# A change to a kernel

A Trainium2 kernel in raw Bass. Each change is traced through the code before it is run; then its result is given, and at the end why.

## The inputs

From the reference program:

~~~python
D_MODEL = 1024
BATCH = 1
SEQ = 1024
DEPTH = 1
DEC_BATCH = 8
DEC_SEQ = 1
PAST_LEN = 8192
PAGE_SIZE = 128
GLA_HEADS = 4
GLA_DV = D_MODEL // GLA_HEADS
GLA_DK = GLA_DV // 2
GLA_GATE_RANK = 16
GLA_TAU = 16.0
GLA_QK = GLA_HEADS * GLA_DK
GLA_V = GLA_HEADS * GLA_DV
ML_HEADS = 4
ML_DH = D_MODEL // ML_HEADS
ML_W = ML_HEADS * ML_DH
CONV_W = 4
CHUNK = 64
PEER_HEADS = 8
PEER_DQ = 256
N_KEYS = 128
N_EXPERTS = N_KEYS * N_KEYS
PEER_TOPK = 16
TOKEN_BLOCK = 256
EPS = 1e-6
SPLITS = (GLA_QK, GLA_QK, GLA_V, GLA_V, GLA_GATE_RANK,
          ML_W, ML_W, ML_W, ML_HEADS, ML_HEADS, ML_W,
          D_MODEL, D_MODEL)
N_IN = (2 * GLA_QK + 2 * GLA_V + GLA_GATE_RANK + 4 * ML_W + 2 * ML_HEADS + 2 * D_MODEL)
kernel_name = "gla_mlstm_peer_hybrid_step"
_drawn_inputs = setup_inputs
def setup_inputs(seed: int = 0) -> dict:
    key = jax.random.key(seed)
    ks = jax.random.split(key, 24)
    nrm = jax.random.normal
    f32 = jnp.float32
    d = D_MODEL
    inp = {}
    inp['x_prompt'] = nrm(ks[0], (BATCH, SEQ, d), f32)
    inp['x_sample'] = nrm(ks[1], (DEC_BATCH, DEC_SEQ, d), f32)
    inp['state_gla'] = 0.3 * nrm(ks[2], (DEPTH, DEC_BATCH, GLA_HEADS, GLA_DK, GLA_DV), f32)
    inp['state_mlstm_c'] = 0.3 * nrm(ks[3], (DEPTH, DEC_BATCH, ML_HEADS, ML_DH, ML_DH), f32)
    inp['state_mlstm_n'] = 0.3 * nrm(ks[4], (DEPTH, DEC_BATCH, ML_HEADS, ML_DH), f32)
    inp['state_mlstm_m'] = nrm(ks[5], (DEPTH, DEC_BATCH, ML_HEADS), f32)
    inp['state_conv'] = nrm(ks[6], (DEPTH, DEC_BATCH, CONV_W - 1, 2 * ML_W), f32)
    inp['norm1_g'] = 1.0 + 0.02 * nrm(ks[7], (DEPTH, d), f32)
    inp['w_in'] = nrm(ks[8], (DEPTH, d, N_IN), f32) * d ** -0.5
    inp['gla_w2'] = nrm(ks[9], (DEPTH, GLA_GATE_RANK, GLA_QK), f32) * GLA_GATE_RANK ** -0.5
    inp['gla_b2'] = 0.1 * nrm(ks[10], (DEPTH, GLA_QK), f32)
    inp['gla_norm_g'] = 1.0 + 0.02 * nrm(ks[11], (DEPTH, GLA_V), f32)
    inp['conv_w'] = nrm(ks[12], (DEPTH, CONV_W, 2 * ML_W), f32) * CONV_W ** -0.5
    inp['conv_b'] = 0.02 * nrm(ks[13], (DEPTH, 2 * ML_W), f32)
    inp['ml_i_b'] = 0.1 * nrm(ks[14], (DEPTH, ML_HEADS), f32)
    inp['ml_f_b'] = (jnp.linspace(3.0, 6.0, ML_HEADS, dtype=f32)[None, :]
                     + 0.1 * nrm(ks[15], (DEPTH, ML_HEADS), f32))
    inp['ml_norm_g'] = 1.0 + 0.02 * nrm(ks[16], (DEPTH, ML_W), f32)
    inp['w_out'] = nrm(ks[17], (DEPTH, d, d), f32) * d ** -0.5
    inp['norm2_g'] = 1.0 + 0.02 * nrm(ks[18], (DEPTH, d), f32)
    inp['peer_wq'] = nrm(ks[19], (DEPTH, d, PEER_HEADS * PEER_DQ), f32) * d ** -0.5
    inp['peer_subkeys'] = nrm(ks[20], (DEPTH, 2, N_KEYS, PEER_DQ // 2), f32) * (PEER_DQ // 2) ** -0.5
    inp['peer_u'] = nrm(ks[21], (DEPTH, N_EXPERTS, d), f32) * d ** -0.5
    inp['peer_v'] = nrm(ks[22], (DEPTH, N_EXPERTS, d), f32) * PEER_HEADS ** -0.5
    inp['final_g'] = 1.0 + 0.02 * nrm(ks[23], (d,), f32)
    return inp
def setup_inputs(seed=0):
    import zlib
    import numpy as np
    out = dict(_drawn_inputs(seed))
    spreads = {}
    factors = {'gla_norm_g': 43.977, 'ml_norm_g': 48.198, 'final_g': 24.081, 'norm2_g': 13.971}
    for name, (base, spread) in spreads.items():
        noise = np.random.default_rng([zlib.crc32(name.encode()), seed]).standard_normal(out[name].shape)
        drawn = base * np.exp(spread * noise) if base else spread * noise
        out[name] = jnp.asarray(drawn.astype(out[name].dtype))
    for name, factor in factors.items():
        out[name] = (out[name] * factor).astype(out[name].dtype)
    return out
~~~

## The kernel

This version passes the check below. Parts that the changes do not touch are left out, as marked.

~~~python
from contextlib import ExitStack
import concourse.bass as bass
from concourse import mybir
F32 = mybir.dt.float32
U32 = mybir.dt.uint32
I32 = mybir.dt.int32
ALU = mybir.AluOpType
ACT = mybir.ActivationFunctionType
AX_X = mybir.AxisListType.X
P = 128
D = 1024
T = 1024
NS = 8
# ... lines 14 to 17 left out
CHUNKS = T // P
TAU = 16.0
EPS = 1e-6
CONV = 4
MLW = 1024
# ... lines 23 to 26 left out
PH = 8
NK = 128
TOPK = 16
SLOTS = PH * TOPK
# ... lines 31 to 33 left out
class Chain:
    def __init__(self, eng, sem, per_step=0, mark=None):
        self.eng, self.sem, self.per_step, self.mark = eng, sem, per_step, mark
        self.base, self.count = 0, 0
    def step(self, n):
# ... lines 39 to 56 left out
    for turn in range(3):
        chain(eng.tensor_scalar(u, y, v, y, ALU.mult, ALU.mult))
        chain(eng.tensor_scalar(u, u, -0.5, 1.5, ALU.mult, ALU.add))
        last = eng.tensor_scalar(y, y, u, None, ALU.mult)
# ... lines 61 to 67 left out
    for turn in range(3):
# ... lines 69 to 71 left out
        last = eng.tensor_tensor(y, y, u, ALU.mult)
# ... lines 73 to 75 left out
def norm1_and_gates(nc, io, res):
    used = []
    with ExitStack() as ctx:
        def sb(name, shape, dt=F32):
            return ctx.enter_context(nc.sbuf_tensor("a_" + name, shape, dt))
        def psum(name, shape):
            return ctx.enter_context(nc.psum_tensor("a_" + name, shape, F32))
        def sem(name):
            used.append(nc.alloc_semaphore(name=name))
            return used[-1]
        x = sb("x", [P, 2, D])
        squares = sb("squares", [P, D])
# ... lines 88 to 111 left out
        rows = sb("rows", [P, P])
# ... lines 113 to 121 left out
        squares_done = sem("a_squares_done")
# ... lines 123 to 143 left out
        w_in = io["w_in"].rearrange("(k p) n -> p k n", p=P)
# ... lines 145 to 155 left out
        def _(pool):
            ident, mask = res["ident"], res["upper"]
            nc.gpsimd.memset(ident[:], 0.0).then_inc(ident_done, 1)
# ... lines 159 to 174 left out
        def _(sp):
# ... lines 176 to 178 left out
            sp.dma_start(w_lr[:], w_in[:, :, C_LR:C_LR + RANK]).then_inc(params_loaded, 16)
            sp.dma_start(w_if[:], w_in[:, :, C_BI:C_BI + 2 * HEADS]).then_inc(params_loaded, 16)
# ... lines 181 to 212 left out
        def _(act):
# ... lines 214 to 218 left out
            def square(chunk):
                n, b, r, turn = chunk
                act.wait_ge(x_loaded[b], 16 * (turn + 1))
                nc.scalar.activation(squares[0:r, :], x[0:r, b, :], ACT.Square,
                                     accum_out=stat[0:r, b, 0:1]).then_inc(squares_done, 1)
# ... lines 224 to 261 left out
        def _(pe):
            ident = res["ident"]
# ... lines 264 to 274 left out
            def gates(chunk, ahead):
# ... lines 276 to 292 left out
                nc.tensor.transpose(rT_ps[0:w, :], rows[:, 0:w], ident[:]).then_inc(rT_done, 1)
            chunks(pe, transpose_x, gates)
        @block.vector
        def _(dve):
# ... lines 297 to 305 left out
            def root(chunk):
                n, b, w, turn = chunk
                norm_chain.step(n)
                dve.wait_ge(squares_done, done(n + 1))
                rsqrt_mean(norm_chain, nc.vector, stat[0:w, b], D).then_inc(rstd_done, 1)
# ... lines 311 to 377 left out
GROUPS = (((C_AQ, DK), (C_AK, DK), (C_AV, DV)), ((C_BQ, DV), (C_BK, DV)), ((C_AG, DV), (C_GA, DV)),
          ((C_BO, DV), (C_GB, DV)), ((C_BV, DV),))
NG = len(GROUPS)
WIDTH = [sum(w for _, w in g) for g in GROUPS]
SUB = 32
NSUB = P // SUB
# ... lines 384 to 399 left out
def mixer(nc, io, res):
    with ExitStack() as ctx:
        def sb(name, shape, dt=F32):
            return ctx.enter_context(nc.sbuf_tensor("b_" + name, shape, dt))
        def psum(name, shape):
            return ctx.enter_context(nc.psum_tensor("b_" + name, shape, F32))
        def sem(name):
            sems.append(nc.alloc_semaphore(name=name))
            return sems[-1]
# ... lines 409 to 433 left out
        cbuf = sb("cbuf", [P, 2, 4, CONV - 1 + P])
# ... lines 435 to 481 left out
        pj = [psum(f"pj{i}", [P, 512]) for i in range(2)]
# ... lines 483 to 497 left out
        proj_done = [sem(f"b_proj_done{g}") for g in range(NG)]
        evac_done = [sem(f"b_evac_done{g}") for g in range(NG)]
        exp_done = [sem(f"b_exp_done{g}") for g in range(NG)]
# ... lines 501 to 512 left out
        y_done = sem("b_y_done")
# ... lines 514 to 518 left out
        squares_done = sem("b_squares_done")
# ... lines 520 to 527 left out
        s_proj_done = [sem(f"b_s_proj_done{g}") for g in range(NG)]
        s_evac_done = [sem(f"b_s_evac_done{g}") for g in range(NG)]
# ... lines 530 to 570 left out
        def _(sp):
# ... lines 572 to 585 left out
            def step(h, c, b, ahead):
                n = h * C0 + c
                if ahead:
                    sp.wait_ge(proj_done[NG - 1], done(n + 1))
# ... lines 590 to 601 left out
            def load_sample(h):
                for a in range(2):
                    cols = bass.ds(a * MLW + h * DV, DV)
                    to = slice(a * DV, (a + 1) * DV)
                    sp.dma_start(s_hist[:, :, to], io["state_conv"][:, :, cols]).then_inc(s_loaded, 16)
                    sp.dma_start(s_taps[:, 0:CONV, to], io["conv_w"][:, cols].partition_broadcast(NS))\
                        .then_inc(s_loaded, 16)
                    sp.dma_start(s_taps[:, CONV, to], io["conv_b"][cols].partition_broadcast(NS)).then_inc(s_loaded, 16)
# ... lines 610 to 622 left out
            def store_sample(h):
# ... lines 624 to 633 left out
                for a in range(2):
                    cols = bass.ds(a * MLW + h * DV, DV)
                    to = slice(a * DV, (a + 1) * DV)
                    sp.dma_start(io["s_conv"][:, 0:CONV - 2, cols], s_hist[:, 1:, to]).then_inc(s_stored, 16)
                    sp.dma_start(io["s_conv"][:, CONV - 2, cols], s_bqk[:, to]).then_inc(s_stored, 16)
            def load_head(h):
                sp.wait_ge(proj_done[NG - 1], done(h * C0))
# ... lines 641 to 675 left out
        def _(pe):
            ident = res["ident"]
# ... lines 678 to 695 left out
            def step(h, c, b, turn, turn1, first_head=None, next_head=None):
# ... lines 697 to 813 left out
        def _(act):
# ... lines 815 to 827 left out
            def evacuate(g, n, b, turn):
                act.wait_ge(proj_done[g], done(n + 1))
                if g == 0:
                    act.wait_ge(s3_done, done(n - 1))
                    nc.scalar.activation(qkv[:, b, :], pj[0][:], ACT.Copy).then_inc(evac_done[0], 1)
                elif g == 1:
                    act.wait_ge(t1_done, done(n - 1))
                    nc.scalar.activation(bqk[:, b, :], pj[1][:], ACT.Copy).then_inc(evac_done[1], 1)
                elif g == 2:
                    act.wait_ge(evac_done[2], done(n))
                    logistic(0, n, eA[:], pj[0][:]).then_inc(exp_done[2], 1)
                elif g == 3:
                    act.wait_ge(gateB_done, done(n))
                    logistic(1, n, eB[:], pj[1][:]).then_inc(evac_done[3], 1)
                else:
                    act.wait_ge(s3_done, done(n))
                    nc.scalar.activation(v1[:, 0:DV], pj[0][:, 0:DV], ACT.Copy).then_inc(evac_done[4], 1)
            def step(h, c, b, turn, ahead):
# ... lines 846 to 859 left out
                act.wait_ge(y_done, done(n + 1))
# ... lines 861 to 875 left out
                nc.scalar.activation(sq[:, 1, :], num[:, 0:DV], ACT.Square, scale=den[:, 2:3], accum_out=stat[:, 0, 1:2])\
                    .then_inc(squares_done, 1)
# ... lines 878 to 885 left out
            with act.Fori(0, HEADS) as h:
                turn = h * (C0 // 2)
                act.wait_ge(s_proj_done[0], done(h + 1))
                nc.scalar.activation(s_qkv[:], pj[0][0:NS, :], ACT.Copy).then_inc(s_evac_done[0], 1)
                act.wait_ge(s_proj_done[1], done(h + 1))
                act.wait_ge(s_stored, 128 * h + 128)
                nc.scalar.activation(s_bqk[:], pj[1][0:NS, :], ACT.Copy).then_inc(s_evac_done[1], 1)
# ... lines 893 to 896 left out
                nc.scalar.activation(s_eA, pj[0][0:NS, :], ACT.Exp, scale=-1.0).then_inc(s_exp_done, 1)
                act.wait_ge(s_proj_done[3], done(h + 1))
                act.wait_ge(gateB_done, done(h * C0))
                nc.scalar.activation(s_eB, pj[1][0:NS, :], ACT.Exp, scale=-1.0).then_inc(s_evac_done[3], 1)
                act.wait_ge(s_proj_done[4], done(h + 1))
                nc.scalar.activation(s_v[:], pj[0][0:NS, 0:DV], ACT.Copy).then_inc(s_evac_done[4], 1)
# ... lines 903 to 919 left out
        def _(dve):
            ident = res["ident"]
# ... lines 922 to 935 left out
            def gate_a(n, h, b):
# ... lines 937 to 940 left out
                nc.vector.tensor_tensor(gateA[:, b, :], pj[0][:, 0:DV], gtmp[:], ALU.mult).then_inc(evac_done[2], 1)
# ... lines 942 to 952 left out
            def step(h, c, b, turn, ahead):
# ... lines 954 to 972 left out
                nc.vector.tensor_copy(cbuf[:, b, :, 0:CONV - 1], cbuf[:, 1 - b, :, P:]).then_inc(cbuf_done, 1)
# ... lines 974 to 990 left out
                last.then_inc(y_done, 1)
# ... lines 992 to 1015 left out
                dve.wait_ge(squares_done, done(n + 1))
# ... lines 1017 to 1120 left out
            with dve.Fori(0, HEADS) as h:
# ... lines 1122 to 1138 left out
                with dve.Fori(0, C0 // 2 - 1) as j:
                    step(h, 2 * j, 0, turn + j, True)
                    step(h, 2 * j + 1, 1, turn + j, True)
                step(h, C0 - 2, 0, turn + C0 // 2 - 1, True)
                step(h, C0 - 1, 1, turn + C0 // 2 - 1, False)
    nc.clear_and_free_semaphores(sems)
    nc.all_engine_barrier()
# ... lines 1146 to 1156 stand in the diff
        eng.wait_ge(sem, count)
def place(m):
    return m // C1, C0 + m % C1, m % 2
COST = {"out": 3.6, "norm2": 4.5, "hT": 2.4, "q": 3.6, "qT": 0.8, "sc": 0.8, "best": 2.4, "sums": 2.2, "pick": 2.6,
        "softmax": 1.0, "idxT": 0.5, "p": 3.6, "gate": 2.0, "pre": 2.5, "t1": 1.5, "powers": 1.2, "conv": 1.0,
        "kq": 1.8, "tap": 1.2, "ev": 0.7, "y": 1.2, "ey": 0.7, "qk": 3.0, "s2": 3.0, "s2e": 1.2, "att": 1.5, "s3": 3.2,
        "num": 1.3, "squares2": 1.0, "cst": 1.3, "mix": 4.5, "s4": 0.8, "mT": 0.5, "pause": 30.0}
def begin_items(n):
    order = [("tile_in", n, 0)] + [("search_in", n, 0)] if n in (0, C0) else [("tile_in", n, 0)]
    if n == C0:
        order += [("pause", n, 0)]
    return order + [("out", n, k) for k in range(4)] + [("norm2", n, 0), ("x2_out", n, 0)]
def search_items(n, after_head, ending):
    order = [("hT", n, 0)]
# ... lines 1171 to 1187 left out
    return order
def prepare_items(n, ending=()):
# ... lines 1190 to 1197 stand in the diff
            order += [("gate", 0, g)]
    order += [("chunk_in", 2, 0)]
    for m in range(STEPS):
        x = m + 1
        def project(g):
            if x == STEPS:
                return []
            more = [("w_in", x // C1 + 1, g)] if x % C1 == C1 - 1 and x + 1 < STEPS else []
            if g == NG - 1 and x + 2 < STEPS:
                more += [("chunk_in", x + 2, 0)]
            return [("p", x, 2 * g), ("p", x, 2 * g + 1)] + more
        def ahead(*items):
# ... lines 1210 to 1219 stand in the diff
        order += [("mix", m, 0)] + ahead(("ev", x, 3)) + [("s4", m, 0)] + ahead(("ev", x, 4))
        order += [("mT", m, 0), ("mix_out", m, 0)]
        if m + 2 < STEPS:
            order += [("gates_in", m + 2, 0)]
        if last:
            order += [("state_out", m // C1, 0)]
            if m + 1 < STEPS:
                order += [("state_in", m // C1 + 1, 0)]
        order += ahead(("gate", x, 3))
        if x < STEPS and x % C1 == C1 - 1 and x + 1 < STEPS:
            order += [("gain_in", x // C1 + 1, 0)]
    return order
# ... lines 1232 to 1251 stand in the diff
                slot.append(("v", i, o))
            k = o + V_LAG if i >= 0 else o + EARLY
            if i + 1 < CHUNKS and k < SLOTS:
                slot.append(("u", i + 1, k))
            slots.append(slot)
        lead = [[("u", i + 2, k)] for k in range(V_LAG)] if i + 2 < CHUNKS else [[]] * V_LAG
        n = i + 1
        ends = []
# ... lines 1260 to 1271 stand in the diff
def merged_schedule():
    def early_rows(hd):
# ... lines 1274 to 1277 left out
    order = with_rows_in(begin_items(0), 0) + search_items(0, early_rows, [])
# ... lines 1279 to 1284 left out
    spans = [(with_rows_in(chain(range(1, C0)), 1), SLOTS - 64, 2 * SLOTS - 20),
             (mixer_items(), 2 * SLOTS - 20, C0 * SLOTS - 64),
# ... lines 1287 to 1292 left out
    for items, lo, hi in spans:
        cost = [COST.get(what, 0.0) for what, n, k in items]
        done_cost, total = 0.0, sum(cost)
# ... lines 1296 to 1304 left out
def merged(nc, io, res):
    with ExitStack() as ctx:
        def sb(name, shape, dt=F32):
            return ctx.enter_context(nc.sbuf_tensor("c_" + name, shape, dt))
        def psum(name, shape):
            return ctx.enter_context(nc.psum_tensor("c_" + name, shape, F32))
        def sem(name):
            return ctx.enter_context(nc.semaphore("c_" + name))
        weights = res["weights"]
        extra = sb("extra", [P, EXTRA])
# ... lines 1315 to 1354 left out
        cbuf = take(4 * (CONV - 1 + P)).rearrange("p (k t) -> p k t", k=4)
# ... lines 1356 to 1365 left out
        statB = take(8).rearrange("p (a b) -> p a b", a=4)
        comb = take(1)
# ... lines 1368 to 1375 stand in the diff
        yt = sb("yt", [P, D])
        Z = sb("Z", [P, ZT * SUB + SUB])
# ... lines 1378 to 1396 left out
        fstat = sb("fstat", [P, 4])
# ... lines 1398 to 1403 left out
        pj = [psum(f"pj{i}", [P, 512]) for i in range(2)]
# ... lines 1405 to 1407 left out
        acc = [psum(f"acc{i}", [P, 512]) for i in range(2)]
        pk = psum("pk", [P, 512])
# ... lines 1410 to 1414 left out
        x_loaded = sem("x_loaded")
        x2_stored = sem("x2_stored")
# ... lines 1417 to 1422 stand in the diff
        zeros_done = sem("zeros_done")
# ... lines 1424 to 1429 left out
        hT_copied = sem("hT_copied")
# ... lines 1431 to 1442 left out
        v_loaded = [sem(f"v_loaded{i}") for i in range(RV)]
        u_used = sem("u_used")
        v_used = sem("v_used")
# ... lines 1446 to 1448 left out
        fill_done = sem("fill_done")
        gelu_s_done = sem("gelu_s_done")
        w_sel_done = sem("w_sel_done")
        residual_done = sem("residual_done")
        squares_done = sem("squares_done")
        y_done = sem("y_done")
        y_stored = sem("y_stored")
# ... lines 1456 to 1464 left out
        w_loaded = [sem(f"w_loaded{g_}") for g_ in range(NG)]
# ... lines 1466 to 1471 stand in the diff
        proj_done = [sem(f"proj_done{g_}") for g_ in range(NG)]
        evac_done = [sem(f"evac_done{g_}") for g_ in range(NG)]
# ... lines 1474 to 1486 left out
        yconv_done = sem("yconv_done")
# ... lines 1488 to 1499 left out
        ident = res["ident"]
        order = merged_schedule()
        u_turn = {(n, k): at for at, (what, n, k) in
                  enumerate([item for item in order if item[0] in ("u", "us")])}
        v_turn = {(n, k): at for at, (what, n, k) in
                  enumerate([item for item in order if item[0] in ("v", "vs")])}
        f_turn = {n: at for at, (what, n, k) in enumerate([item for item in order if item[0] == "final"])}
        def rows_of(n):
            return P if n < CHUNKS else NS
# ... lines 1509 to 1514 left out
        def _(sp):
            def search_in(n):
                if n:
                    sp.wait_ge(mT_done, STEPS)
                    sp.wait_ge(mix_stored, 16 * STEPS)
# ... lines 1520 to 1523 left out
                else:
                    for c in range(2):
                        sp.dma_start(vb[:, c, 0:DK], io["peer_subkeys"][c]).then_inc(keys_loaded, 16)
                    sp.dma_start(fg[:], io["final_g"].partition_broadcast(P)).then_inc(fg_loaded, 16)
                sp.dma_start(g2, io["norm2_g"].partition_broadcast(P)).then_inc(params_loaded, 16)
                sp.dma_start(wq_b, io["peer_wq"].rearrange("(k p) n -> p k n", p=P)[:, 5:KT, :]).then_inc(wq_loaded, 16)
            def tile_in(n):
                after(sp, x2_stored, 16 * n)
                after(sp, out_done, n)
# ... lines 1533 to 1538 left out
            def x2_out(n, rows):
                sp.wait_ge(h2_done, n + 1)
                sp.dma_start(res["x2_d"][n, 0:rows], x2[0:rows]).then_inc(x2_stored, 16)
                sp.dma_start(res["h2_d"][n, 0:rows], h2p[0:rows]).then_inc(h2_stored, 16)
            def h2_in(n):
                sp.wait_ge(h2_stored, 16 * n + 16)
# ... lines 1545 to 1560 stand in the diff
                sp.wait_ge(h2_stored, 16 * CHUNKS + 16)
                sp.wait_ge(u_used, u_turn[CHUNKS - 2, SLOTS - 1] + 1)
                for to in places:
                    sp.dma_start(h2[to, 0, :], res["h2_d"][CHUNKS, 0:NS]).then_inc(rows_loaded, 16)
                sp.wait_ge(idx_done, CHUNKS * PH + PH)
                for k, to in enumerate(places):
                    sp.dma_start(idx_r[to, :], idx[0:NS, slot, :, k]).then_inc(places_loaded, 16)
                sp.wait_ge(g_done, CHUNKS + 1)
                for k, to in enumerate(places):
                    sp.dma_start(g_r[to, :], g[0:NS, slot].rearrange("p (h k) -> p h k", h=PH)[:, :, k])\
# ... lines 1571 to 1584 left out
            def chunk_in(x):
                h, c, b = place(x)
                if x >= 2:
                    sp.wait_ge(proj_done[NG - 1], x - 1)
# ... lines 1589 to 1594 left out
            def weights_in(h, group):
                after(sp, proj_done[group], h * C1)
                at = 0
                for first, width in GROUPS[group]:
                    sp.dma_start(w[group][:, :, at:at + width],
                                 io["w_in"].rearrange("(k p) n -> p k n", p=P)
                                 [:, :, first + h * width:first + (h + 1) * width]).then_inc(w_loaded[group], 16)
                    at += width
            def gates_in(m):
# ... lines 1604 to 1606 left out
                sp.dma_start(mb[:, b, :], res["m_d"][h, c * P:(c + 1) * P].partition_broadcast(P)).then_inc(m_loaded[b], 16)
                sp.dma_start(dcy[:, b, :], res["decay_d"][c, :, h * P:(h + 1) * P]).then_inc(m_loaded[b], 16)
# ... lines 1609 to 1618 stand in the diff
                sp.dma_start(io["p_c"][h].rearrange("(t p) v -> p t v", p=P), C[:, :, 0:DV]).then_inc(state_stored, 16)
                sp.dma_start(io["p_n"][h].rearrange("(t p) -> p t", p=P),
                             C[:, :, DV:DV + 1].rearrange("p t a -> p (t a)")).then_inc(state_stored, 16)
            def conv_out(m):
                h = m // C1
# ... lines 1624 to 1631 left out
            for what, n, k in order:
# ... lines 1633 to 1636 left out
                elif what == "x2_out":
                    x2_out(n, rows_of(n))
# ... lines 1639 to 1645 stand in the diff
                    spread_sample()
                elif what == "mixer_in":
# ... lines 1648 to 1652 left out
                elif what == "w_in":
                    weights_in(n, k)
                elif what == "gates_in":
                    gates_in(n)
                elif what == "state_in":
# ... lines 1658 to 1668 stand in the diff
            nc.gpsimd.memset(Z[:], 0.0).then_inc(zeros_done, 1)
            def gather(out, table, at, loaded):
                nc.gpsimd.indirect_dma_start(out=out, out_offset=None, in_=io[table],
                                             in_offset=bass.IndirectOffsetOnAxis(ap=at, axis=0)).then_inc(loaded, 16)
            for what, n, k in order:
                if what == "u":
                    turn, b = u_turn[n, k], n % RING
                    if k % TOPK == 0:
                        pool.wait_ge(idx_done, n * PH + k // TOPK + 1)
                    after(pool, u_used, turn - RU + 1)
                    gather(ub[:, turn % RU, :], "peer_u", idx[:, b, k // TOPK, k % TOPK:k % TOPK + 1],
                           u_loaded[turn % RU])
                elif what == "v":
                    turn, t = v_turn[n, k], token(k)
# ... lines 1683 to 1698 left out
        def _(pe):
            for what, n, k in order:
                rows, b, hh = rows_of(n), n % 2, n * PH + k
                if what == "out":
                    half, part = k // 2, k % 2
# ... lines 1704 to 1726 left out
                elif what == "q":
# ... lines 1728 to 1731 left out
                    pe.wait_ge(hT_copied, n + 1)
# ... lines 1733 to 1739 left out
                elif what == "qT":
                    pe.wait_ge(q_copied, hh + 1)
                    after(pe, qT_copied, hh)
                    after(pe, idxT_copied, min(n, CHUNKS))
                    for c in range(2):
                        last = nc.tensor.matmul(pY[:, c * P:c * P + rows], qs[0:rows, c * DK:(c + 1) * DK],
                                                ident[0:rows, 0:rows], start=True, stop=True)
                    last.then_inc(qT_done, 1)
                elif what == "sc":
                    pe.wait_ge(qT_copied, hh + 1)
                    after(pe, scores_used, hh)
# ... lines 1751 to 1754 left out
                elif what == "idxT":
                    pe.wait_ge(idx_done, n * PH + PH)
                    pe.wait_ge(qT_copied, n * PH + PH)
# ... lines 1758 to 1776 stand in the diff
                    if part == 0:
                        pe.wait_ge(h_loaded[b], 16 * (n // 2) + 16)
# ... lines 1779 to 1781 left out
                        else:
                            after(pe, evac_done[4 - g_], n)
                    for kt in range(4 * part, 4 * part + 4):
                        last = nc.tensor.matmul(pj[g_ % 2][:, 0:WIDTH[g_]], hc[:, b, kt, :], w[g_][:, kt, :],
                                                start=(kt == 0), stop=(kt == KT - 1))
                    if part == 1:
                        last.then_inc(proj_done[g_], 1)
                elif what == "t1":
                    pe.wait_ge(evac_done[0], n + 1)
                    pe.wait_ge(evac_done[1], n + 1)
                    after(pe, mT_done, n)
                    after(pe, mix_done, n)
                    for t in range(4):
                        nc.tensor.transpose(pW[:, t * P:(t + 1) * P], bqk[:, t * P:(t + 1) * P], ident[:])
                    for t in range(2):
                        last = nc.tensor.transpose(pY[:, t * P:(t + 1) * P], qkv[:, b, t * DK:(t + 1) * DK], ident[:])
# ... lines 1798 to 1804 stand in the diff
                                         qI[:, i * SUB:(i + 1) * SUB], start=True, stop=True)
                    nc.tensor.transpose(pW[:, 2 * P:3 * P], kI[:, NSUB, :], ident[:])
                    for t in range(2):
                        nc.tensor.matmul(pY[:, 384:512], qkT[:, 2 + t, :], qkT[:, t, :], start=(t == 0), stop=(t == 1))
                    for t in range(2):
                        nc.tensor.transpose(pW[:, t * P:(t + 1) * P], qkT[:, 2 + t, :], ident[:])
# ... lines 1811 to 1829 left out
                elif what == "s4":
                    pe.wait_ge(mix_done, n + 1)
                    for t in range(2):
# ... lines 1833 to 1861 stand in the diff
            act.wait_ge(zeros_done, 1)
            act_chain = Chain(act, act_order)
            def logistic(to, of):
                act_chain(nc.scalar.activation(to, of, ACT.Exp, scale=-1.0))
                act_chain(nc.scalar.activation(to, to, ACT.Ln, bias=1.0))
                return nc.scalar.activation(to, to, ACT.Exp, scale=-1.0)
            for what, n, k in order:
                rows, b, hh = rows_of(n), n % 2, n * PH + k
                if what == "hT":
# ... lines 1871 to 1880 left out
                    last.then_inc(hT_copied, 1)
# ... lines 1882 to 1908 left out
                elif what == "ey":
                    act.wait_ge(yconv_done, n + 1)
                    logistic(ey, y).then_inc(ey_done, 1)
                elif what == "ev":
                    act.wait_ge(proj_done[k], n + 1)
                    if k == 0:
                        after(act, s3_done, n - 1)
                        nc.scalar.activation(qkv[:, b, :], pj[0][:], ACT.Copy).then_inc(evac_done[0], 1)
                    elif k == 1:
                        after(act, t1_done, n)
                        after(act, conv_stored, 32 * (n // C1))
                        nc.scalar.activation(bqk, pj[1][:], ACT.Copy).then_inc(evac_done[1], 1)
                    elif k == 2:
                        after(act, gateB_done, n)
                        logistic(eA, pj[0][:]).then_inc(gate_in_done, 1)
                    elif k == 3:
                        act.wait_ge(evac_done[2], n + 1)
                        logistic(eA, pj[1][:]).then_inc(evac_done[3], 1)
                    else:
                        after(act, s3_done, n)
                        nc.scalar.activation(v1[:, 0:DV], pj[0][:, 0:DV], ACT.Copy).then_inc(evac_done[4], 1)
# ... lines 1930 to 1943 left out
                elif what == "mT":
                    act.wait_ge(s4_done, n + 1)
                    after(act, mix_stored, 16 * n)
# ... lines 1947 to 1951 left out
                elif what == "gelu":
                    act.wait_ge(u_used, u_turn[n, SLOTS - 1] + 1)
                    after(act, w_done, n)
# ... lines 1955 to 1976 stand in the diff
                    heads = slice(k * PH // 2, (k + 1) * PH // 2)
                    act.wait_ge(u_used, u_turn[n, (k + 1) * PH // 2 - 1] + 1)
                    nc.scalar.activation(a_r[:, heads], a_r[:, heads], ACT.Gelu).then_inc(gelu_s_done, 1)
        @block.vector
        def _(dve):
# ... lines 1982 to 1987 left out
            nc.vector.tensor_reduce(sel[:], ident[:].rearrange("p (k t) -> p t k", t=NS), AX_X, ALU.add)\
# ... lines 1989 to 1992 left out
            def norm2(n, b, rows):
# ... lines 1994 to 1998 left out
                for half in range(2):
                    cols = slice(half * 512, (half + 1) * 512)
# ... lines 2001 to 2063 left out
            def before_step(m):
# ... lines 2065 to 2069 left out
                nc.vector.tensor_copy(refs[:, 0:NSUB], dcy[:, b, SUB // 2 - 1::SUB])
                step_chain(nc.vector.tensor_copy(refs[:, NSUB:], dcy[:, b, P - 1:P]))
                nc.vector.tensor_tensor(dif[:, 0:NSUB + 1, :], bc(refs, 2, P), bc(dcy[:, b, :], 1, NSUB + 1), ALU.subtract)
                step_chain(nc.vector.tensor_tensor(dif[:, NSUB + 1, :].rearrange("p (i t) -> p i t", i=NSUB),
                                                   dcy[:, b, :].rearrange("p (i t) -> p i t", i=NSUB),
                                                   bc(refs[:, 0:NSUB], 2, SUB), ALU.subtract))
                nc.vector.tensor_scalar(dif_flat, dif_flat, TAU * CLAMP, None, ALU.min).then_inc(dif_done, 1)
                nc.vector.tensor_scalar(pw, mb[:, b, :], gate_of(c, h, 0), 0.0, ALU.subtract, ALU.max)\
                    .then_inc(pw_in_done, 1)
# ... lines 2079 to 2085 stand in the diff
                dve.wait_ge(dif_exp_done, m + 1)
                dve.wait_ge(e0_done, m + 1)
                nc.vector.scalar_tensor_tensor(out=qI, in0=pY[:, 0:P], scalar=GLA_SCALE, in1=dif[:, NSUB + 1, :],
# ... lines 2089 to 2091 left out
                nc.vector.tensor_tensor(kI, bc(pY[:, P:2 * P], 1, NSUB + 1), dif[:, 0:NSUB + 1, :], ALU.mult)
# ... lines 2093 to 2106 left out
            def gate(x, g_):
# ... lines 2108 to 2114 left out
                if g_ == 2:
                    nc.vector.tensor_tensor(gateA[:, b, :], pj[0][:, 0:DV], gtmp, ALU.mult).then_inc(evac_done[2], 1)
# ... lines 2117 to 2135 left out
            def mix_heads(m):
# ... lines 2137 to 2141 left out
                after(dve, s4_done, m)
# ... lines 2143 to 2149 left out
            def final_norm(n, rows):
                chain = final_chain
                dve.wait_ge(fg_loaded, 16)
# ... lines 2153 to 2165 stand in the diff
                    norm2(n, b, rows)
                elif what == "best":
# ... lines 2168 to 2177 left out
                elif what == "u":
                    turn = u_turn[n, k]
# ... lines 2180 to 2182 left out
                    nc.vector.tensor_tensor_reduce(ub[:, turn % RU, :], ub[:, turn % RU, :], h2[:, b, :], 1.0, 0.0,
                                                   ALU.mult, ALU.add, a[:, b, k:k + 1]).then_inc(u_used, 1)
                elif what == "weigh":
# ... lines 2186 to 2191 stand in the diff
                    turn = u_turn[n, k]
                    if k == 0:
                        dve.wait_ge(rows_loaded, 32 * TOPK)
                    dve.wait_ge(u_loaded[turn % RU], 16 * (turn // RU) + 16)
                    nc.vector.tensor_tensor_reduce(ub[:, turn % RU, :], ub[:, turn % RU, :], h2[:, 0, :],
                                                   1.0, 0.0, ALU.mult, ALU.add, a_r[:, k:k + 1]).then_inc(u_used, 1)
# ... lines 2198 to 2210 left out
                elif what == "y":
# ... lines 2212 to 2219 left out
                    else:
                        last.then_inc(yconv_done, 1)
# ... lines 2222 to 2233 left out
def build(nc, io):
    with ExitStack() as ctx:
        ctx.enter_context(nc.allow_non_contiguous_dma(reason="small vectors laid over partitions"))
        def sb(name, shape, dt=F32):
            return ctx.enter_context(nc.sbuf_tensor(name, shape, dt))
        def dram(name, shape):
            return nc.dram_tensor(name, shape, F32, kind="Internal").ap()
        res = {
            "ident": sb("ident", [P, P]),
# ... lines 2243 to 2253 left out
            "w_loaded": [ctx.enter_context(nc.semaphore(f"w_loaded{g}")) for g in range(NG)],
# ... lines 2255 to 2284 left out
    arrays, io = {}, {}
# ... lines 2286 to 2289 left out
        io[name] = nc.dram_tensor(f"in_{name}", a.shape, _mybir.dt.from_np(a.dtype), kind="ExternalInput").ap()
    for name, shape in _OUTS.items():
        io[name] = nc.dram_tensor(f"out_{name}", shape, _mybir.dt.float32, kind="ExternalOutput").ap()
# ... lines 2293 to 2296 left out
~~~

## The check

Each version is built for the chip and then run in the instruction-level simulator with its race detector on. The run must end, and the outputs must be finite and agree with the reference within bounds. A version can fail by a data race, a semaphore race, a deadlock, NaN or inf, wrong values, a read of memory that it has not written, or a refusal by the build. The simulator fills memory that was never written with NaN and refuses most reads of bytes that still belong to an earlier tile.

## Change 1, to the kernel above

~~~diff
--- before.py
+++ after.py
@@ -1146,11 +1146,11 @@
 C1 = CHUNKS - C0
 STEPS = HEADS * C1
 RU = 4
-RV = 5
+RV = 7
 V_LAG = 4
 TILES = CHUNKS + 1
 RING = 5
-ZT = 64
+ZT = 32
 EXTRA = 13200
 def after(eng, sem, count):
     if count > 0:
@@ -1190,8 +1190,8 @@
     return begin_items(n) + search_items(n, lambda hd: [], list(ending))
 def mixer_items():
     order = [("mixer_in", 0, 0)] + [("chunk_in", x, 0) for x in range(2)] + [("gain_in", 0, 0)]
-    order += [("w_in", 0, g) for g in range(NG)] + [("gates_in", x, 0) for x in range(2)] + [("state_in", 0, 0)]
-    order += [("pause", 0, 0)]
+    order += [("w_in", 0, g) for g in range(NG)] + [("gates_in", x, 0) for x in range(2)] + [("state_in", 0, 0), ("tail_in", 0, 0)]
+    order += [("pause", 0, 0)] * 2
     for g in range(NG):
         order += [("p", 0, 2 * g), ("p", 0, 2 * g + 1), ("ev", 0, g)]
         if g in (2, 3):
@@ -1210,10 +1210,12 @@
             return list(items) if x < STEPS else []
         last = m % C1 == C1 - 1
         order += [("pre", m, 0), ("t1", m, 0)]
-        if last:
-            order += [("conv_out", m, 0)]
         order += [("powers", m, 0)] + project(0) + [("conv", m, 0), ("kq", m, 0), ("tap", m, 0)] + ahead(("ev", x, 0))
         order += project(1) + [("y", m, j) for j in range(1, CONV)] + [("ey", m, 0)] + ahead(("ev", x, 1))
+        if x < STEPS and x % C1 == C1 - 1:
+            order += [("conv_out", x, 0)]
+        if last and x < STEPS:
+            order += [("tail_in", x // C1, 0)]
         order += project(2) + [("qk", m, 0), ("s2", m, 0)] + ahead(("ev", x, 2))
         order += project(3) + [("s2e", m, 0), ("att", m, 0)] + ahead(("gate", x, 2))
         order += [("s3", m, 0), ("num", m, 0), ("squares2", m, 0), ("cst", m, 0)] + project(4)
@@ -1232,20 +1234,22 @@
 def rows_items():
     slots = []
     for i in range(-1, CHUNKS):
-        extra = {20: [("xr_in", i + 1, 0)]}
+        extra = {20: [("xr_in", i, 0)] if i >= 0 else []}
         if i >= 0:
-            extra[36], extra[68] = [("fill", i, 2)], [("fill", i, 3)]
+            for part in range(2, 8):
+                extra.setdefault(16 * part - 10, []).append(("fill", i, part))
         if 0 <= i < C0 - 2:
             extra[60] = [("h2_in", i + 2, 0)]
         if i == CHUNKS - 1:
-            extra[2] = [("spread", CHUNKS, 0)]
-            extra[38] = [("start", CHUNKS, 0)]
+            extra[2] = [("spread", CHUNKS, 0), ("xr_in", CHUNKS, 0)]
             for h in range(PH):
                 extra.setdefault(40 + 4 * h, []).append(("us", CHUNKS, h))
                 extra.setdefault(84 + 4 * h, []).append(("vs", CHUNKS, h))
             extra[58] = [("gelu_s", CHUNKS, 0), ("weigh_s", CHUNKS, 0)]
             extra[74] = [("gelu_s", CHUNKS, 1), ("weigh_s", CHUNKS, 1)]
-            extra[122] = [("squares", CHUNKS, 0), ("final", CHUNKS, 0), ("store_y", CHUNKS, 0)]
+            extra.setdefault(120, []).append(("sum", CHUNKS, 0))
+            extra.setdefault(121, []).append(("squares", CHUNKS, 0))
+            extra.setdefault(124, []).extend([("final", CHUNKS, 0), ("store_y", CHUNKS, 0)])
         for o in range(SLOTS):
             slot = list(extra.get(o, []))
             if i >= 0:
@@ -1260,12 +1264,12 @@
         if n < CHUNKS:
             ends += [("gelu", n, 0)] + lead[0] + [("weigh", n, 0)] + lead[1] + [("wT", n, 0)]
         if i >= 0:
-            ends += [("squares", i, 0)]
+            ends += [("sum", i, 0), ("squares", i, 0)]
         ends += lead[2]
         if i >= 0:
             ends += [("final", i, 0), ("store_y", i, 0)]
         if n < CHUNKS:
-            ends += [("fill", n, 0), ("fill", n, 1), ("start", n, 0)] + lead[3]
+            ends += [("fill", n, 0), ("fill", n, 1)] + lead[3]
         slots[-1] += ends
     return slots
 EARLY = 3 * (PH - 1)
@@ -1368,8 +1372,8 @@
         mixA, mix = take(DV), take(DV)
         mixT = take(2 * P).rearrange("p (k t) -> p k t", k=2)
         subT = sb("subT", [P, 2, NK])
-        xr = sb("xr", [P, D])
         h2 = sb("h2", [P, 2, D])
+        ys = h2[0:NS, 1, :]
         fg = sb("fg", [P, D])
         ub = sb("ub", [P, RU, D])
         vb = sb("vb", [P, RV, D])
@@ -1417,6 +1421,9 @@
         h2_stored = sem("h2_stored")
         h2_loaded = [sem(f"h2_loaded{b}") for b in range(2)]
         xr_loaded = sem("xr_loaded")
+        xs_loaded = sem("xs_loaded")
+        ys_stored = sem("ys_stored")
+        sum_done = sem("sum_done")
         fg_loaded = sem("fg_loaded")
         mT_loaded = sem("mT_loaded")
         consts_done = sem("consts_done")
@@ -1466,6 +1473,7 @@
         taps_loaded = sem("taps_loaded")
         gains_loaded = sem("gains_loaded")
         state_loaded = sem("state_loaded")
+        tail_loaded = sem("tail_loaded")
         state_stored = sem("state_stored")
         conv_stored = sem("conv_stored")
         mix_stored = sem("mix_stored")
@@ -1545,16 +1553,20 @@
                 if n >= 2:
                     sp.wait_ge(u_used, u_turn[n - 2, SLOTS - 1] + 1)
                 sp.dma_start(h2[:, n % 2, :], res["h2_d"][n]).then_inc(h2_loaded[n % 2], 16)
-            def xr_in(n, rows):
+            def xr_in(n):
                 sp.wait_ge(x2_stored, 16 * n + 16)
-                after(sp, residual_done, n)
-                sp.dma_start(xr[0:rows], res["x2_d"][n, 0:rows]).then_inc(xr_loaded, 16)
+                if n < CHUNKS:
+                    after(sp, y_stored, 16 * n)
+                    sp.dma_start(yt[:], res["x2_d"][n]).then_inc(xr_loaded, 16)
+                else:
+                    sp.wait_ge(u_used, u_turn[CHUNKS - 1, SLOTS - 1] + 1)
+                    sp.dma_start(ys, res["x2_d"][n, 0:NS]).then_inc(xs_loaded, 16)
             def store_y(n):
                 sp.wait_ge(y_done, f_turn[n] + 1)
                 if n < CHUNKS:
                     sp.dma_start(io["y_prompt"][n * P:(n + 1) * P], yt[:]).then_inc(y_stored, 16)
                 else:
-                    sp.dma_start(io["y_sample"], yt[0:NS, :]).then_inc(y_stored, 16)
+                    sp.dma_start(io["y_sample"], ys).then_inc(ys_stored, 16)
             def spread_sample():
                 slot = CHUNKS % RING
                 places = [slice(k * NS, (k + 1) * NS) for k in range(TOPK)]
@@ -1609,10 +1621,11 @@
                 sp.dma_start(fcb[:, b, :], res["fc_d"][h, c:c + 1].partition_broadcast(P)).then_inc(m_loaded[b], 16)
             def state_in(h):
                 after(sp, state_stored, 48 * h)
-                after(sp, yconv_done, h * C1)
                 sp.dma_start(S, res["S_d"][h]).then_inc(state_loaded, 16)
                 sp.dma_start(C.rearrange("p t n -> p (t n)"), res["C_d"][h]).then_inc(state_loaded, 16)
-                sp.dma_start(cbuf[:, :, P:], res["tail_d"][h].rearrange("p (k j) -> p k j", k=4)).then_inc(state_loaded, 16)
+            def tail_in(h):
+                after(sp, yconv_done, h * C1)
+                sp.dma_start(cbuf[:, :, P:], res["tail_d"][h].rearrange("p (k j) -> p k j", k=4)).then_inc(tail_loaded, 16)
             def state_out(h):
                 sp.wait_ge(state_done, h * C1 + C1)
                 sp.dma_start(io["p_gla"][h], S).then_inc(state_stored, 16)
@@ -1639,7 +1652,7 @@
                 elif what == "h2_in":
                     h2_in(n)
                 elif what == "xr_in":
-                    xr_in(n, rows_of(n))
+                    xr_in(n)
                 elif what == "store_y":
                     store_y(n)
                 elif what == "spread":
@@ -1658,11 +1671,14 @@
                     state_in(n)
                 elif what == "state_out":
                     state_out(n)
+                elif what == "tail_in":
+                    tail_in(n)
                 elif what == "conv_out":
                     conv_out(n)
                 elif what == "mix_out":
                     mix_out(n)
-            sp.wait_ge(y_stored, 16 * (CHUNKS + 1))
+            sp.wait_ge(y_stored, 16 * CHUNKS)
+            sp.wait_ge(ys_stored, 16)
         @block.gpsimd
         def _(pool):
             nc.gpsimd.iota(iota_i[:], [[1, TOPK]], base=0, channel_multiplier=0).then_inc(consts_done, 1)
@@ -1758,19 +1774,8 @@
                     nc.tensor.transpose(pY[:, 3 * P:4 * P], idxf[:], ident[:]).then_inc(idxT_done, 1)
                 elif what == "wT":
                     pe.wait_ge(w_done, n + 1)
-                    after(pe, fill_done, 4 * n)
+                    after(pe, fill_done, 8 * n)
                     nc.tensor.transpose(pk[:, 0:P], weight[:], ident[:]).then_inc(wT_done, 1)
-                elif what == "start":
-                    pe.wait_ge(xr_loaded, 16 * n + 16)
-                    if n < CHUNKS:
-                        after(pe, y_done, n)
-                    else:
-                        pe.wait_ge(hT_copied, n + 1)
-                    for half in range(2):
-                        to = acc[half][:] if n < CHUNKS else pj[half][0:NS, :]
-                        last = nc.tensor.matmul(to, ident[0:rows, 0:rows],
-                                                xr[0:rows, half * 512:(half + 1) * 512], start=True, stop=False)
-                    last.then_inc(residual_done, 1)
                 elif what == "p":
                     g_, part = k // 2, k % 2
                     h, c, b = place(n)
@@ -1798,7 +1803,7 @@
                     last.then_inc(t1_done, 1)
                 elif what == "s2":
                     pe.wait_ge(s2_ready, n + 1)
-                    pe.wait_ge(state_loaded, 48 * (n // C1) + 48)
+                    pe.wait_ge(state_loaded, 32 * (n // C1) + 32)
                     for i in range(NSUB):
                         m_ = (i + 1) * SUB
                         nc.tensor.matmul(pY[0:m_, 256 + i * SUB:256 + (i + 1) * SUB], kI[:, i, 0:m_],
@@ -1833,29 +1838,33 @@
                         last = nc.tensor.transpose(pW[:, t * P:(t + 1) * P], mix[:, t * P:(t + 1) * P], ident[:])
                     last.then_inc(s4_done, 1)
                 elif what == "v":
-                    if k % 2 == 0:
+                    if k % 2 < 1:
                         continue
-                    if k % SUB == 1:
-                        pe.wait_ge(fill_done, 4 * n + k // SUB + 1)
+                    if k % (ZT // 2) == 1:
+                        pe.wait_ge(fill_done, 8 * n + k // (ZT // 2) + 1)
+                    if k == 1:
+                        after(pe, squares_done, n)
                     for half in range(2):
-                        for o in (k - 1, k):
+                        for o in range(k - 1, k + 1):
                             turn, s, j, at = v_turn[n, o], o // NSUB, o % NSUB, o % ZT
                             if half == 0:
                                 pe.wait_ge(v_loaded[turn % RV], 16 * (turn // RV) + 16)
                             lo = at * SUB + SUB - 1 - s
                             last = nc.tensor.matmul(acc[half][j * SUB:(j + 1) * SUB, :], Z[:, lo:lo + SUB],
                                                     vb[:, turn % RV, half * 512:(half + 1) * 512],
-                                                    start=False, stop=(s == SUB - 1), tile_position=(0, j * SUB))
+                                                    start=(s == 0), stop=(s == SUB - 1), tile_position=(0, j * SUB))
                             if half == 1:
                                 last.then_inc(v_used, 1)
                 elif what == "vs":
                     turn = v_turn[n, k]
+                    if k == 0:
+                        pe.wait_ge(hT_copied, n + 1)
                     pe.wait_ge(w_sel_done, 1 + k // (PH // 2))
                     pe.wait_ge(v_loaded[turn % RV], 16 * (turn // RV) + 16)
                     for half in range(2):
                         last = nc.tensor.matmul(pj[half][0:NS, :], w_sel[:, k, :],
                                                 vb[:, turn % RV, half * 512:(half + 1) * 512],
-                                                start=False, stop=(k == PH - 1))
+                                                start=(k == 0), stop=(k == PH - 1))
                     last.then_inc(v_used, 1)
         @block.scalar
         def _(act):
@@ -1955,22 +1964,20 @@
                     nc.scalar.activation(ga[:], a[:, b, :], ACT.Gelu).then_inc(gelu_done, 1)
                 elif what == "fill":
                     act.wait_ge(wT_done, n + 1)
-                    if 4 * n + k >= 2:
-                        old, quarter = divmod(4 * n + k - 2, 4)
-                        act.wait_ge(v_used, v_turn[old, quarter * SUB + SUB - 1] + 1)
-                    part = SUB // NSUB
+                    if 8 * n + k >= 2:
+                        old, part = divmod(8 * n + k - 2, 8)
+                        act.wait_ge(v_used, v_turn[old, (part + 1) * ZT // 2 - 1] + 1)
+                    span, step = ZT // 2 * SUB, ZT // 2 // NSUB
                     nc.scalar.activation(
-                        Z[:, (k % 2) * SUB * SUB:(k % 2 + 1) * SUB * SUB]
-                        .rearrange("p (s j c) -> p j s c", j=NSUB, c=SUB)[:, :, :, SUB - 1],
-                        pk[:, 0:P].rearrange("p (j s) -> p j s", j=NSUB)[:, :, part * k:part * (k + 1)],
+                        Z[:, (k % 2) * span:(k % 2 + 1) * span].rearrange("p (s j c) -> p j s c", j=NSUB, c=SUB)[:, :, :, SUB - 1],
+                        pk[:, 0:P].rearrange("p (j s) -> p j s", j=NSUB)[:, :, step * k:step * (k + 1)],
                         ACT.Copy).then_inc(fill_done, 1)
                 elif what == "squares":
-                    turn = v_turn[n, SLOTS - 1 if n < CHUNKS else PH - 1]
-                    act.wait_ge(v_used, turn + 1)
-                    after(act, y_stored, 16 * f_turn[n])
+                    act.wait_ge(sum_done, f_turn[n] + 1)
+                    total = yt if n < CHUNKS else ys
                     for half in range(2):
-                        of = acc[half][:] if n < CHUNKS else pj[half][0:NS, :]
-                        last = nc.scalar.activation(yt[0:rows, half * 512:(half + 1) * 512], of,
+                        dead = acc[half][:] if n < CHUNKS else pj[half][0:NS, :]
+                        last = nc.scalar.activation(dead, total[0:rows, half * 512:(half + 1) * 512],
                                                     ACT.Square, accum_out=fin[0:rows, half:half + 1])
                     last.then_inc(squares_done, 1)
                 elif what == "gelu_s":
@@ -2079,7 +2086,7 @@
             def convolve_in(m):
                 dve.wait_ge(t1_done, m + 1)
                 if m % C1 == 0:
-                    dve.wait_ge(state_loaded, 48 * (m // C1) + 48)
+                    dve.wait_ge(tail_loaded, 16 * (m // C1) + 16)
                 step_chain(nc.vector.tensor_copy(cbuf[:, :, 0:CONV - 1], cbuf[:, :, P:]))
                 nc.vector.tensor_copy(cbuf[:, :, CONV - 1:], pW[:].rearrange("p (k t) -> p k t", k=4)).then_inc(cbuf_done, 1)
             def decayed(m):
@@ -2153,13 +2160,21 @@
                 dve.wait_ge(squares_done, f_turn[n] + 1)
                 chain(nc.vector.tensor_tensor(fstat[0:rows, 0:1], fin[0:rows, 0:1], fin[0:rows, 1:2], ALU.add))
                 chain(rsqrt_mean(chain, nc.vector, fstat[0:rows], D))
+                total = yt if n < CHUNKS else ys
+                nc.vector.scalar_tensor_tensor(out=total[0:rows, :], in0=total[0:rows, :], scalar=fstat[0:rows, 2:3],
+                                               in1=fg[0:rows, :], op0=ALU.mult, op1=ALU.mult).then_inc(y_done, 1)
+            def residual(n, rows):
+                dve.wait_ge(v_used, v_turn[n, SLOTS - 1 if n < CHUNKS else PH - 1] + 1)
+                if n < CHUNKS:
+                    dve.wait_ge(xr_loaded, 16 * n + 16)
+                else:
+                    dve.wait_ge(xs_loaded, 16)
+                total = yt if n < CHUNKS else ys
                 for half in range(2):
                     cols = slice(half * 512, (half + 1) * 512)
                     of = acc[half][:] if n < CHUNKS else pj[half][0:NS, :]
-                    last = nc.vector.scalar_tensor_tensor(out=yt[0:rows, cols], in0=of,
-                                                          scalar=fstat[0:rows, 2:3], in1=fg[0:rows, cols],
-                                                          op0=ALU.mult, op1=ALU.mult)
-                last.then_inc(y_done, 1)
+                    last = nc.vector.tensor_tensor(total[0:rows, cols], total[0:rows, cols], of, ALU.add)
+                last.then_inc(sum_done, 1)
             for what, n, k in order:
                 rows, b = rows_of(n), n % 2
                 if what == "norm2":
@@ -2186,6 +2201,8 @@
                     dve.wait_ge(gelu_done, n + 1)
                     after(dve, wT_done, n)
                     nc.vector.tensor_tensor(weight[:], ga[:], g[:, n % RING, :], ALU.mult).then_inc(w_done, 1)
+                elif what == "sum":
+                    residual(n, rows)
                 elif what == "final":
                     final_norm(n, rows)
                 elif what == "us":
~~~

### Trace

1. The hunks in order.
 - Constants: `RV` 5→7, `ZT` 64→32.
 - `mixer_items`: adds a `tail_in` item and a second pause, and moves `conv_out`.
 - `rows_items`: `xr_in` for tile i instead of i+1, fills in eight parts, no `start`, new `sum` items.
 - Buffers: `xr` is gone, and `ys` is a view of `h2[0:NS, 1, :]`.
 - Semaphores: adds `xs_loaded`, `ys_stored`, `sum_done`, `tail_loaded`.
 - SP: `xr_in` loads into `yt` or `ys`; `store_y` and `state_in` are altered, and `tail_in` is new.
 - PE: `start` removed; `wT`, `s2`, `v` and `vs` are altered.
 - ACT: `fill` and `squares` are altered.
 - DVE: the `convolve_in` wait changes, `residual` is new, and `final_norm` works in place.

2. Space per partition. `vb` grows by 2 × 4096 = 8192 bytes. `xr` gives back 4096. `Z` shrinks from 2080 to 1056 floats, 4096 bytes. The net is zero, and `ys` adds none.

3. Does `Z` at 32 positions still isolate one column? Position `at` holds its weights in column 32·at+31, and the window starts at 32·at+31−s.
 - o=0: s=0, window 31..62. Column 31 is in and 63 is out.
 - o=47: at=15, s=11, window 500..531. Column 511 sits at offset 11.
 - o=127: at=31, s=31, window 992..1023.
 - o=31: s=7, window 1016..1047, inside 1056.

 Every window picks output row s.

4. Fill geometry. `span` = 16·32 = 512 and `step` = 4. The `Z` half rearranges to s=4, j=4, c=32, so the output is [128,4,4]. The input `pk` view takes s from 4k to 4k+3 for the four j, also [128,4,4]. For k=3 the slots are o=48..63, s=12..15, in the half at 512. The order matches `o // NSUB`, `o % NSUB`.

5. Can a fill overwrite a half still being read? Fill (n,2) has 8n+2−2 → part 0 of n, and waits for v_used past `v_turn[n,15]`. Fill (n,0) waits for part 6 of n−1 (o=111), and fill (n,1) for o=127. A window for at=15 crosses 512, but with s=3 it ends at column 539, while the other half's fill writes first at 543. A window for at=16 with s=28 starts at 515. Nothing touches shared bytes.

6. Does the item order let those waits end? Fill parts 2..7 stand at slots 22, 38, 54, 70, 86 and 102. Part 2 needs o=15 and serves the pair at k=33, whose wait is 8n+3. Part 7 needs o=95 and serves k=113 with wait 8n+8. Parts 0 and 1 stand at the end of the previous turn. `wT` waits for 8n, and all eight parts of n−1 precede it. In the last turn, the plain assignments `extra[58]` and `extra[74]` hit no key holding a fill; keys 40+4h and 84+4h use setdefault.

7. Accumulation without the seed matmul. `start=(s == 0)` holds for o=0..3, one in each 32-partition quadrant j, covering all 512 columns. The Trainium skill's PSUM page says that `first_mm` clears the bank over the quadrants written and that groups in different quadrants are independent. So o=1 does not clear o=0's bits, and o=4 adds in quadrant 0. The sample uses `start=(k == 0)` on `pj[half][0:NS]` at slot 84. Each sum starts fresh.

8. The removed `start` carried waits on `xr_loaded`, `y_done` and `hT_copied`. The accumulator guard is now `after(pe, squares_done, n)` at k=1. For n=3 it needs three squares items, tiles 0..2. Squares waits for `sum_done`, so DVE's read of `acc` and ACT's dead write both end before PE restarts the bank. The sample's `hT_copied` wait moved to `vs` k=0, which also waits for `w_sel_done`. The load waits moved to `residual`.

9. Values of the residual. `yt` receives x2 of tile n, then `tensor_tensor(total, total, of, ALU.add)` adds the accumulator. One PSUM input is legal on VectorE. `v_used` ≥ `v_turn[n,127]`+1 comes first; for the sample it is `vs` 7 at slot 112, placed before the even v item, so the pair rule does not shift counts. ACT then squares `yt` into fp32 PSUM, a legal ScalarE write, with sums in `fin`. DVE scales in place after `squares_done`, so ACT's read is over.

10. Is `yt` reloaded too early? `xr_in(i)` at slot 20 waits for `y_stored` 16·i. For i=0 no wait is needed; for i=7 it is 112, and exactly seven prompt stores have been issued. The sample has its own semaphore, so it cannot satisfy this count. DVE waits for `xr_loaded` 16n+16, and the next load cannot start before that tile's store.

11. `squares` lost its `y_stored` wait, which had also protected `fin`. The finals run 0..6, the sample, then 7. For tile 7 ACT waits for `sum_done` ≥ 9; that sum follows the sample's final on DVE, whose first chained operation has already consumed `fin`. The protection persists through `sum_done`.

12. Who else uses `ys`? `h2` half 1 serves odd tiles, last tile 7. `xr_in(8)` at slot 2 of the last turn waits for `u_turn[7, SLOTS - 1] + 1`, and u(7,127) stands in turn 6. The sample's products read `h2[:, 0, :]`. It also waits for `x2_stored` 144, and the sample tile is stored by then since `spread` before it needs `h2_stored` 144. At the end SP waits for 128 on `y_stored` and 16 on `ys_stored`, matching the issues.

13. `tail_in` for head h waits for `yconv_done` h·C1. In the list it follows y(m,3) with m+1 = h·C1, so `cbuf` has been read. `convolve_in` at a head's first step waits for 16h+16, one load per head. Head 0 gets its item next to `state_in` 0.

14. `state_in` now has two loads, and `s2` waits for 32h+32. Its dropped `yconv_done` wait concerned `cbuf`, while `S` and `C` stay behind `state_stored` 48h. DVE no longer waits for the state directly. Its update of `S` and `C` is in lines left out; the item order puts `cst` after `s3`, which PE reaches after `s2`.

15. `conv_out(x)` is issued after ev(x,1), when `bqk` holds chunk x, the last of a head. The later ev(x+1,1) waits for `conv_stored` 32·((x+1)//C1), so the overwrite is held. The final x = STEPS−1 is issued at m = STEPS−2. `conv_out`'s own waits are in lines left out.

16. `RV` = 7: the semaphores, buffer index and PE wait all use `RV`. The gather's slot wait is in a line left out. `u` and `v` gathers keep their list order, and no printed wait points at a later item.

17. Weighing: no printed place fails. The riskiest new access is PE restarting `acc` with a start flag while DVE and ACT still use that bank; `after(pe, squares_done, n)` with ACT's `sum_done` wait closes it. Remaining risk lies in the unprinted state update on DVE and in how the simulator treats four open quadrant groups. The forecast is a pass.

Verdict before the run: it passes the check (chance of passing: 85 in 100).

### Result

The version passed the check. It also gave the right result on a Trainium2 chip.

## Why change 1 passed

A near version deadlocked:

~~~text
DeadlockException: Deadlock detected!
simulate(): machine quiescent with 18 timeline(s) still parked — deadlock:
  core 0 I-12012: parked on SemWait { wait: SyncWait { sync_type: semaphore, id: 154, ant_name: Some("c_v_used"), wait_mode: sem_ge_imm, wait_value: Some(897), wait_reg: None }, receive_overhead_ns: 8 }
  core 0 I-18465: parked on SemWait { wait: SyncWait { sync_type: semaphore, id: 162, ant_name: Some("c_squares_done"), wait_mode: sem_ge_imm, wait_value: Some(8), wait_reg: None }, receive_overhead_ns: 12 }
[cut]
~~~

From that version to this one:

~~~diff
--- before.py
+++ after.py
@@ -1844,5 +1844,5 @@
                         pe.wait_ge(fill_done, 8 * n + k // (ZT // 2) + 1)
                     if k == 1:
-                        after(pe, squares_done, f_turn[n])
+                        after(pe, squares_done, n)
                     for half in range(2):
                         for o in range(k - 1, k + 1):
~~~

The place most easily broken is the new restart of `acc`. With the `start` item gone, `start=(s == 0)` opens the banks, so PE must hold until the previous tile's readers have finished, yet must not wait for work queued behind it.

In the code, `final` items run for tiles 0 to 6, then the sample, then tile 7, so `f_turn[7]` is 8 and `f_turn[CHUNKS]` is 7. The guard `after(pe, squares_done, n)` asks 7 at tile 7. Tiles 0 to 6 supply that. The sample cannot, because its sum needs `vs` matmuls that PE issues after this wait.

The near version asked `f_turn[n]`, the same number for n = 0 to 6 but 8 for n = 7. The message shows exactly `c_squares_done` parked at 8. The eighth increment is the sample's, whose `squares` stands at slot 121 of the last turn, behind `vs` items on the blocked PE queue. The other named wait, `c_v_used` at 897, equals 7 × 128 + 1, the first `v` of tile 7; it is likely a Pool gather waiting for a `vb` slot.

The rule comes from the code: a count wait must not need an increment that depends on later work of the waiting queue. On the passing side, ACT's `sum_done` wait puts DVE's reads of `acc` before `squares_done`.

The trace in hindsight. The forecast was right. Step 8 decided it, by following `squares_done` back through `sum_done`, and step 17 named the same line. Step 8 is short, though: it ran n = 3 and not n = 7, the one tile under this guard where n and `f_turn[n]` differ. Step 11 had the order "0..6, the sample, then 7" but did not carry it to the PE wait, and step 16 asserted that no printed wait points at a later item without that number. Steps 14, 15 and 16 rested partly on left-out lines. The passing runs settle for this version the doubts on the DVE state update, the waits of `conv_out`, the gather's slot wait and the four open quadrant groups.

To carry over. When a counted wait replaces a removed item and one tile runs out of numerical order, compute the wait for the tile beside that exception, and check that every increment it needs comes from work not queued behind the wait.
